# A change to a kernel

A Trainium2 kernel in raw Bass. Each change is traced through the code before it is run; then its result is given, and at the end why.

## The inputs

From the reference program:

~~~python
D_MODEL = 1024
BATCH = 1
SEQ = 512
DEPTH = 2
N_MIXERS = 2
HEAD_DIM = 64
ROPE_THETA = 10000.0
NORM_EPS = 1e-6
NSA_HEADS = 16
NSA_KV_HEADS = 4
CMP_LEN = 32
CMP_STRIDE = 16
CMP_HIDDEN = 256
SLC_LEN = 64
SLC_TOPK = 16
WIN_LEN = 512
FORCE_BONUS = 1e4
SLC_Q_CHUNK = 16
NSA_IN_DIM = NSA_HEADS * HEAD_DIM + 6 * NSA_KV_HEADS * HEAD_DIM + 3 * NSA_HEADS
SWA_HEADS = 16
SWA_KV_HEADS = 2
SWA_WINDOW = 128
SWA_IN_DIM = SWA_HEADS * HEAD_DIM + 2 * SWA_KV_HEADS * HEAD_DIM
Q_BLOCK = 128
D_FF = 2816
CONV_WIDTH = 3
N_A = (DEPTH + 1) // 2
N_B = DEPTH // 2
N_MIXERS_2 = 4
ROPE_THETA_2 = 500000.0
LN_EPS = 1e-5
RMS_EPS = 1e-6
MAX_POS_OFFSET = 4096
DIFF_HEADS = 8
DIFF_HEAD_DIM = 64
FOX_HEADS = 16
FOX_HEAD_DIM = 64
MLA_HEADS = 16
MLA_NOPE = 64
MLA_ROPE = 32
MLA_V = 64
MLA_Q_RANK = 384
MLA_KV_RANK = 256
MOBA_HEADS = 16
MOBA_HEAD_DIM = 64
MOBA_BLOCK = 256
MOBA_TOPK = 3
MOBA_Q_CHUNK = 32
PARTIAL_ROT = 64 // 4
DEEPNORM_ALPHA = (2 * DEPTH) ** 0.25
def setup_inputs(seed=0):
    out = dict(first_inputs(seed))
    for name, value in second_inputs(seed + 1).items():
        if name != "x":
            out[name + "_2"] = value
    return out
def setup_inputs(seed=0):
    import zlib
    import numpy as np
    out = dict(_drawn_inputs(seed))
    spreads = {}
    factors = {'nsa_cmp_pe': 5.905,
     'nsa_gate_b': 3.392,
     'swa_sinks': 2.851,
     'ffn_conv_b': 3.724,
     'norm_mix': 5.32,
     'norm_final': 2.709,
     'diff_lambda_q1_2': 200.0,
     'diff_lambda_q2_2': 8.0,
     'diff_lambda_k2_2': 8.0,
     'diff_subln_g_2': 117.378,
     'ffn_conv_b_2': 8.0,
     'swa_b_o': 8.0,
     'diff_lambda_k1_2': 8.0}
    for name, (base, spread) in spreads.items():
        noise = np.random.default_rng([zlib.crc32(name.encode()), seed]).standard_normal(out[name].shape)
        drawn = base * np.exp(spread * noise) if base else spread * noise
        out[name] = __import__('jax').numpy.asarray(drawn.astype(out[name].dtype))
    for name, factor in factors.items():
        out[name] = (out[name] * factor).astype(out[name].dtype)
    return out
~~~

## The kernel

This version passes the check below. Parts that the changes do not touch are left out, as marked.

~~~python
from contextlib import ExitStack
import numpy as np
import concourse.bass as bass
from concourse import mybir
F32 = mybir.dt.float32
F32R = mybir.dt.float32r
I32 = mybir.dt.int32
ALU = mybir.AluOpType
ACT = mybir.ActivationFunctionType
AX = mybir.AxisListType
P = 128
S = 512
D = 1024
KT = D // P
QT = S // P
# ... lines 16 to 18 left out
FT = FF // P
NCMP = 32
GROUPS = 4
CT = 8
# ... lines 23 to 31 left out
OUT_TILES, GU_TILES, DN_CHUNKS = 8, 2 * FT, FT * KT // CT
# ... lines 33 to 44 left out
NORMS = [("rms", MIX, None), ("rms", FFN, None), ("rms", MIX + 1, None), ("rms", FFN + 1, None),
# ... lines 46 to 49 left out
SC_HALF_PI, SC_BIAS, SC_SINK, SC_LAM, SC_GAIN, SC_EPS, SC_ONE = 0, 1, 9, 25, 32, 34, 36
CAUSAL = dict(
    k0=[0, 0, 0, 0], w=[128, 256, 384, 512], off=[0, 128, 384, 768],
# ... lines 53 to 55 left out
SLIDING = dict(
    k0=[0, 0, 128, 256], w=[128, 256, 256, 256], off=[0, 128, 384, 640],
# ... lines 58 to 71 left out
def chunk_at(kind, part, y=0):
# ... lines 73 to 80 left out
        before = next(z for z in range(8) if sum(CMP_AFTER[:z + 1]) > y)
# ... lines 82 to 88 left out
def proj_bank(x):
    return 6 + x % 2
def bank_at(kind, part, y=0):
    return proj_bank([x for x in ORDER[kind] if x[0] != "cmp"].index((part, y)))
# ... lines 93 to 98 left out
def before(name, kind):
    return sum(TOTALS[name][:LAYERS.index(kind)])
# ... lines 101 to 103 left out
    for kind in LAYERS:
# ... lines 105 to 127 left out
def four_layers(nc, x_in, stream, params, consts, positions, out, forget_rows):
    layers = plan()
    with ExitStack() as ctx:
        def sb(name, shape, dt=F32):
            return ctx.enter_context(nc.sbuf_tensor(name, shape, dt))
        def sem(name):
            return ctx.enter_context(nc.semaphore(name))
        X = sb("X", [P, KT * S])
# ... lines 136 to 142 left out
        WK = sb("WK", [P, 6, S])
# ... lines 144 to 148 left out
        ONE_F = sb("ONE_F", [P, P])
        PR = sb("PR", [P, PARAM_N])
        ST = sb("ST", [P, 5, QT])
        SD = sb("SD", [P, 2, 8 * QT])
        SC = sb("SC", [P, 38])
        GT = sb("GT", [P, 48 * QT])
        NM = sb("NM", [P, 2, 4])
        SM = sb("SM", [P, 2, 4])
# ... lines 157 to 180 left out
        FRH = at("FRH", o + 51200, S, F32R, 16)
        FRL = at("FRL", o + 56320, S, F32R, 16)
# ... lines 183 to 208 left out
        PS = ctx.enter_context(nc.psum_tensor("PS", [P, 8, S], F32))
# ... lines 210 to 217 left out
        chunk_split = sem("chunk_split")
        chunk_used = sem("chunk_used")
        x_updated = sem("x_updated")
        consts_ready = sem("consts_ready")
        angles_ready = sem("angles_ready")
        tables_ready = sem("tables_ready")
# ... lines 224 to 235 stand in the diff
        normed = sem("normed")
        h_hi = sem("h_hi")
# ... lines 238 to 252 left out
        mv_lo = sem("mv_lo")
        padded = sem("padded")
        m_scores = sem("m_scores")
        m_max = sem("m_max")
        m_probs = sem("m_probs")
# ... lines 258 to 267 left out
        out_lo = sem("out_lo")
        forget_read = sem("forget_read")
        forget_act = sem("forget_act")
        forget_dve = sem("forget_dve")
# ... lines 272 to 308 left out
        def tile(buf, t, off=0, n=S, p0=0, p1=P):
            if isinstance(t, int):
                return buf[p0:p1, t * S + off:t * S + off + n]
            return buf[p0:p1, bass.ds(t * S + off, n)]
# ... lines 313 to 316 left out
        class Steps:
            def __init__(self, eng, done):
                self.eng, self.done, self.base, self.k, self.i, self.per = eng, done, 0, 0, None, 0
            def sig(self, ins):
                ins.then_inc(self.done, 1)
                self.k += 1
            def wait(self):
                here = self.base + self.k
                self.eng.wait_ge(self.done, here if self.i is None else self.i * self.per + here)
            def link(self, ins):
                self.sig(ins)
                self.wait()
# ... lines 329 to 337 left out
        def _(sp):
# ... lines 339 to 371 left out
            for t in range(KT):
                sp.wait_ge(normed, 3 * KT + t + 1)
                sp.dma_start(out[:, t * S:(t + 1) * S], tile(X, t)).then_inc(out_landed, 16)
            sp.wait_ge(out_landed, 16 * KT)
        @block.gpsimd
        def _(pool):
            pool.wait_ge(ones_ready, 1)
            def split_one(c, i=0):
# ... lines 380 to 384 left out
                pool.tensor_scalar(hi[:, 32:], raw[:, w, 32:], 1.0, 1.0, ALU.mult, ALU.mult).then_inc(chunk_hi, 1)
                pool.wait_ge(chunk_hi, i * SLOTS + (c + 1))
                pool.tensor_tensor(WL[:, w], raw[:, w], hi.bitcast(F32), ALU.subtract
                                   ).then_inc(chunk_split, 1)
            def split(c, end):
                loops = (end - c) // SLOTS
                if loops > 1:
                    with pool.Fori(0, loops) as i:
                        for y in range(SLOTS):
                            split_one(c + y, i)
                    c += loops * SLOTS
                for c in range(c, end):
                    split_one(c)
# ... lines 398 to 402 left out
            def merged(n, q):
# ... lines 404 to 406 left out
                def scale(m, b):
# ... lines 408 to 413 left out
                def k_rest(u, c):
                    y = u % 2
                    pool.wait_ge(chunk_split, c)
                    pool.wait_ge(k_hi, before("k_hi", kind) + u + 1)
                    pool.tensor_tensor(MKL[0:HD, y, 0], RQ[0:HD, 1], MKH[0:HD, y, 0].bitcast(F32), ALU.subtract)
                    pool.tensor_tensor(MKL[HD:P, y, 1], RQ[HD:P, 1], MKH[HD:P, y, 1].bitcast(F32), ALU.subtract
                                       ).then_inc(k_lo, 1)
                    pool.wait_ge(k_lo, before("k_lo", kind) + u + 1)
                def out_rest(t):
                    pool.wait_ge(out_hi, before("out_hi", kind) + t + 1)
                    pool.tensor_tensor(tile(HL, t), O[:, t], tile(HH, t).bitcast(F32), ALU.subtract
                                       ).then_inc(out_lo, 1)
                split(q["proj_chunk"] + 3, c - 1)
                if kind == "diff":
                    k_rest(0, c - 1)
                split(c - 1, c)
# ... lines 430 to 443 stand in the diff
                        split(min(c + 1, last), min(c + 2, last))
                        if u < 7:
                            k_rest(u + 1, min(c + 2, last))
                    split(min(c + 2, last), min(c + 3, last))
                    c += 3
                if kind == "diff":
                    for t in range(1, 8, 2):
                        pool.wait_ge(post_hi, t + 1)
                        pool.tensor_tensor(tile(HL, t), WK[:, 4 + t % 2], tile(HH, t).bitcast(F32), ALU.subtract
# ... lines 453 to 455 left out
            def grouped(n, q):
# ... lines 457 to 459 left out
                def scale(m):
# ... lines 461 to 471 left out
                def out_rest(t):
                    pool.wait_ge(out_hi, before("out_hi", kind) + t + 1)
                    pool.tensor_tensor(tile(HL, t), O[:, t], tile(HH, t).bitcast(F32), ALU.subtract
                                       ).then_inc(out_lo, 1)
# ... lines 476 to 498 left out
            split(done, N_CHUNKS)
        @block.tensor
        def _(pe):
            def products(w, to, his, los, n_k=CT, start=True, stop=True, k0=0):
                for k in range(n_k):
                    h = WH[:, w, (k0 + k) * P:(k0 + k + 1) * P]
                    l = WL[:, w, (k0 + k) * P:(k0 + k + 1) * P]
                    pe.matmul(to, h, his[k], start=start and k == 0, stop=False)
# ... lines 507 to 518 stand in the diff
            def sums(to, squares):
                for b in range(QT):
                    last = pe.matmul(to(b), squares[:, b * P:(b + 1) * P], ONE_F[:, 0:1], start=True, stop=True)
                return last
# ... lines 523 to 526 left out
            def keep_busy(bank, n):
                for _ in range(n):
                    pe.matmul(PS[:, bank, 0:3 * P], IDR[:], MSK[:].rearrange("p a b -> p (a b)"), start=True, stop=True)
            def norm(k):
                ln = NORMS[k][0] == "ln"
# ... lines 532 to 552 stand in the diff
                ns, ng = len(steps), len(shape["groups"])
                def proj(part, y=0, k0=0, k1=CT):
                    c = c0 + chunk_at(kind, part, y)
                    if k0 == 0:
                        pe.wait_ge(chunk_split, c + 1)
                    last = products(c % SLOTS, PS[:, bank_at(kind, part, y)], h_his[k0:k1], h_los[k0:k1], k1 - k0,
                                    k0 == 0, k1 == CT, k0)
                    if k1 == CT:
                        last.then_inc(chunk_used, 1)
                def turn_v(i):
                    pe.wait_ge(mv_out, before("mv_out", kind) + i + 1)
                    if i >= 2:
                        pe.wait_ge(mv_lo, before("mv_lo", kind) + i - 1)
                    for b in range(QT):
                        last = pe.transpose(PS[:, 4 + i % 2, b * P:(b + 1) * P], WK[:, 4 + i % 2, b * P:(b + 1) * P], IDF[:])
                    last.then_inc(mv_turned, 1)
                def compress(j):
# ... lines 570 to 572 left out
                    pe.wait_ge(chunk_split, c + 1)
# ... lines 574 to 592 left out
                def scores(m):
# ... lines 594 to 597 left out
                    for s, places in enumerate(steps):
                        x = ns * m + s
                        if x >= 3:
                            pe.wait_ge(m_probs, before("m_probs", kind) + x - 2)
                        for t, a in places:
                            w, k0 = shape["w"][t], shape["k0"][t]
# ... lines 604 to 661 left out
                def fill(m):
                    u, i = divmod(m, per)
                    if not nsa:
# ... lines 665 to 668 left out
                        k0, k1 = {13: (0, 2), 14: (2, 4), 15: (4, 5), 16: (5, 6), 17: (6, 7)}.get(m, (0, 0))
# ... lines 670 to 688 left out
                    k0, k1 = {31: (0, 3), 32: (3, 5), 33: (5, 7)}.get(m, (0, 0))
# ... lines 690 to 756 left out
            def merged(n, q, k_norm):
                kind, c0 = q["kind"], q["proj_chunk"]
                fox = kind == "fox"
                def proj(x):
                    pe.wait_ge(chunk_split, c0 + x + 1)
                    products((c0 + x) % SLOTS, PS[:, proj_bank(x)], h_his, h_los).then_inc(chunk_used, 1)
                def turn_v(u):
                    x = 3 * u + (3 if fox else 2)
                    pe.wait_ge(mv_out, before("mv_out", kind) + u + 1)
                    for b in range(QT):
                        last = pe.transpose(PS[:, proj_bank(x), b * P:(b + 1) * P], WK[:, 4 + u % 2, b * P:(b + 1) * P],
                                            IDF[:])
                    last.then_inc(mv_turned, 1)
                def scores(m):
# ... lines 771 to 777 left out
                    for step, bank in enumerate(TILES_OF_BANK):
                        if m:
                            pe.wait_ge(m_probs, before("m_probs", kind) + 3 * (m - 1) + step + 1)
# ... lines 781 to 807 left out
                def values(m):
# ... lines 809 to 812 left out
                    if h == 0:
                        pe.wait_ge(mv_lo, before("mv_lo", kind) + u + 1)
                    waited = 0
                    for j, g, place, width in CAUSAL["blocks"]:
# ... lines 817 to 822 left out
                        if fox:
                            pe.matmul(to, MV[:, y, j, h], ph, start=j == 0, stop=False)
                            last = pe.matmul(to, MV[:, y, j, h], plo, start=False, stop=end)
                        else:
                            pe.matmul(to, MV[:, y, j, 0], ph, start=j == 0, stop=False)
                            pe.matmul(to, MV[:, y, j, 0], plo, start=False, stop=False)
# ... lines 829 to 841 stand in the diff
                            pe.wait_ge(k_lo, before("k_lo", kind) + u + 1)
# ... lines 843 to 848 stand in the diff
                        if more:
# ... lines 850 to 855 stand in the diff
                        turn(2 * u, (2,))
                        if more:
                            pe.wait_ge(q_lo, before("q_lo", kind) + u + 2)
                            proj(3 * u + 6)
# ... lines 860 to 873 stand in the diff
                for u in range(8):
                    more = u < 7
                    if more:
# ... lines 877 to 883 left out
                    if more:
                        pe.wait_ge(mv_lo, before("mv_lo", kind) + u + 1)
# ... lines 886 to 895 left out
                for t in range(8):
                    pe.wait_ge(post_sq, t + 1)
                    sums(lambda b: PS[:, 4, QT * t + b:QT * t + b + 1], WK[:, t % 2]).then_inc(post_sum, 1)
                keep_busy(7, 8)
                for t in range(8):
                    pe.wait_ge(post_diag, t + 1)
                    if t >= 2:
                        pe.wait_ge(post_out, t - 1)
# ... lines 904 to 915 stand in the diff
                c = q["gu_chunk"]
                def pair(f, i, j):
                    for y in range(2):
                        pe.wait_ge(chunk_split, i * 4 + (c + 2 * f + y + 1))
# ... lines 920 to 924 left out
                first_two(c, h_wait(2 * n + 1))
                if n:
                    pe.wait_ge(gated, n * FT)
                for y in range(2, 4):
                    pe.wait_ge(chunk_split, c + y + 1)
# ... lines 930 to 935 left out
                for half in range(2):
# ... lines 937 to 939 left out
                    def down_last(kk):
                        pe.wait_ge(chunk_split, c + kk + 1)
# ... lines 942 to 949 left out
                    def down(kk, i, start, stop):
                        pe.wait_ge(chunk_split, i * 4 + (c + kk + 1))
# ... lines 952 to 980 left out
        def _(act):
            own = Steps(act, act_step)
            def norm(k):
                kind, gain, bias = NORMS[k]
                act.preload_act_table(ACT.Sqrt)
                for t in range(KT):
                    if k == 0:
                        act.wait_ge(x_landed[t // 2], 16)
# ... lines 989 to 1002 stand in the diff
                        return
                    if kind == "ln":
                        act.wait_ge(normed, KT * (k - 5) + t + 1)
                    act.activation(tile(HH, t), normalised(k, t), ACT.Copy).then_inc(h_hi, 1)
                for t in range(KT):
                    act.wait_ge(scaled_x, KT * k + t + 1)
                    if kind == "ln":
                        act.activation(tile(X, t), WK[:, t % 4], ACT.Identity, scale=param("norms", gain * KT + t),
                                       bias=param("norms", bias * KT + t)).then_inc(normed, 1)
# ... lines 1012 to 1017 left out
            def grouped(n, q):
# ... lines 1019 to 1024 left out
                def evac_k(r, part, y):
# ... lines 1026 to 1030 left out
                    else:
                        act.activation(WK[:, r % 2], bank, ACT.Identity, bias=param("b_qkv", 8)).then_inc(k_out[kind], 1)
                def evac_q(u):
# ... lines 1034 to 1038 left out
                    if nsa:
                        act.activation(WK[:, 0], bank, ACT.Copy, scale=0.125).then_inc(q_out[kind], 1)
# ... lines 1041 to 1053 left out
                def evac_v(i, part, y):
# ... lines 1055 to 1059 left out
                    else:
                        act.activation(WK[:, 4], bank, ACT.Identity, bias=param("b_qkv", 9)).then_inc(mv_out, 1)
# ... lines 1062 to 1070 left out
                def cmp_first():
                    act.wait_ge(cmp_done, 1)
                    act.wait_ge(padded, before("padded", kind) + 1)
# ... lines 1074 to 1080 left out
                def exps(m, s):
                    act.wait_ge(m_max, before("m_max", kind) + ns * m + s + 1)
                    b = m % 2
                    for t, a in steps[s]:
                        w, o = shape["w"][t], shape["off"][t]
                        last = act.activation(GP[:, b, o:o + w], PS[:, (ns * m + s) % 3, a:a + w], ACT.Exp,
                                              bias=NM[:, b, t:t + 1], accum_out=SM[:, b, t:t + 1])
# ... lines 1088 to 1115 left out
                def out_first(t):
                    act.wait_ge(m_out, before("m_out", kind) + 2 * t + 2)
                    act.activation(tile(HH, t), O[:, t], ACT.Copy).then_inc(out_hi, 1)
# ... lines 1119 to 1194 left out
            def merged(n, q):
                kind, c0 = q["kind"], q["proj_chunk"]
                fox = kind == "fox"
# ... lines 1198 to 1204 left out
                def plain_q(u):
                    bank, y = tile_of(3 * u + 1), u % 2
                    act.activation(MQ[0:HD, y, 0], bank[0:HD], ACT.Copy, scale=0.125)
                    act.activation(MQ[HD:P, y, 1], bank[HD:P], ACT.Copy, scale=0.125)
                    act.activation(MQ1[0:HD, y, 0], bank[0:HD], ACT.Copy, scale=0.125)
                    act.activation(MQ1[HD:P, y, 1], bank[HD:P], ACT.Copy, scale=0.125).then_inc(q_hi, 1)
# ... lines 1211 to 1221 left out
                def evac_q(u):
# ... lines 1223 to 1225 left out
                    act.activation(WK[:, 0], bank, ACT.Copy, scale=0.125).then_inc(q_out[kind], 1)
# ... lines 1227 to 1241 left out
                def v_first(u):
                    y = u % 2
                    act.wait_ge(mv_turned, before("mv_turned", kind) + u + 1)
                    bank = PS[:, proj_bank(3 * u + (3 if fox else 2))]
                    if fox:
                        to, src = MV[:, y, :, :, 0:HD], bank.rearrange("p (t h d) -> p t h d", t=QT, h=2)
                    else:
                        to, src = MV[:, y, :, 0], bank.rearrange("p (t d) -> p t d", t=QT)
                    act.activation(to, src, ACT.Copy).then_inc(mv_hi, 1)
                def exps(m, b):
                    for step, bank in enumerate(TILES_OF_BANK):
# ... lines 1253 to 1257 left out
                        last.then_inc(m_probs, 1)
# ... lines 1259 to 1273 left out
                def out_first(t):
                    act.wait_ge(m_out, before("m_out", kind) + 2 * t + 2)
                    act.activation(tile(HH, t), O[:, t], ACT.Copy).then_inc(out_hi, 1)
                if fox:
                    bank = tile_of(0)
                    act.activation(WK[0:16, 0], bank[0:16], ACT.Identity, bias=param("b_f", 0, 1, 0, 16)
                                   ).then_inc(forget_read, 1)
                    plain_q(0)
                    act.wait_ge(forget_dve, 1)
                    own.link(act.activation(WK[0:16, 2], WK[0:16, 1], ACT.Exp, scale=-1.0))
                    act.activation(WK[0:16, 3], WK[0:16, 2], ACT.Ln, bias=1.0).then_inc(forget_act, 1)
                    plain_k(0)
                    act.wait_ge(forget_dve, 2)
                    act.dma_start(forget_rows[0], FRH[:].bitcast(F32)).then_inc(rows_landed, 16)
# ... lines 1288 to 1297 stand in the diff
                            turned_first(2 * u - 1, (2,))
                        exps(2 * u, 0)
                        if more:
                            plain_q(u + 1)
                            load_rows(u + 1)
# ... lines 1303 to 1309 stand in the diff
                        turned_first(2 * u, (2,))
                        if more:
# ... lines 1312 to 1324 stand in the diff
                    return
                act.preload_act_table(ACT.Exp)
# ... lines 1327 to 1329 left out
                act.activation(SC[:, SC_LAM + 2:SC_LAM + 4], SC[:, SC_LAM:SC_LAM + 2], ACT.Exp).then_inc(lam_act, 1)
# ... lines 1331 to 1333 left out
                v_first(0)
                for u in range(8):
                    more = u < 7
# ... lines 1337 to 1356 left out
            def feed_forward(n, q):
                c = q["gu_chunk"]
                act.preload_act_table(ACT.Silu)
                with act.Fori(0, FT // 2) as i:
                    for y in range(2):
# ... lines 1362 to 1364 left out
                        act.activation(WK[:, y], PS[:, 2 * y], ACT.Identity, scale=param("conv", cw + 2),
                                       bias=param("conv", cw + 3)).then_inc(conv_first, 1)
# ... lines 1367 to 1373 left out
            for n, q in enumerate(layers):
# ... lines 1375 to 1384 left out
                if q["kind"] == "diff":
                    act.preload_act_table(ACT.Sqrt)
                    act.wait_ge(m_out, before("m_out", "diff") + 8)
                    for t in range(8):
                        if t >= 2:
                            act.wait_ge(post_sum, t - 1)
                        act.activation(WK[:, t % 2], O[:, t], ACT.Square).then_inc(post_sq, 1)
# ... lines 1392 to 1405 left out
        def _(dve):
# ... lines 1407 to 1409 left out
            def split(src, hi, lo):
                own.link(dve.tensor_copy(hi, src))
                return dve.tensor_tensor(lo, src, hi.bitcast(F32), ALU.subtract)
            def diagonals(to, factors):
# ... lines 1414 to 1463 stand in the diff
                        if t >= 4:
                            dve.wait_ge(h_lo[t % 2], KT // 2 * k + (t - 4) // 2 + 1)
                        dve.scalar_tensor_tensor(out=normalised(k, t), in0=tile(X, t),
                                                 scalar=param("norms", gain * KT + t), in1=PS[:, 3],
                                                 op0=ALU.mult, op1=ALU.mult).then_inc(scaled_x, 1)
                        if t % 2:
                            lo(t - 1)
                if kind == "ln" and k < 8:
                    lo(KT - 2)
            def grouped(n, q):
# ... lines 1474 to 1477 left out
                def pad():
                    dve.memset(GKL[HD:P, 0].bitcast(F32), 0.0)
                    dve.memset(GKL[0:HD, 1].bitcast(F32), 0.0).then_inc(padded, 1)
                    dve.wait_ge(padded, before("padded", kind) + 1)
                def rope(src, to, out_of, done, k):
# ... lines 1483 to 1485 left out
                    own.wait()
                    own.link(dve.tensor_tensor(WK[:, 2], WK[:, 2], RS[:], ALU.mult))
                    dve.tensor_tensor(to, WK[:, 3], WK[:, 2], ALU.add).then_inc(done, 1)
# ... lines 1489 to 1507 left out
                def rest_v(i):
                    dve.wait_ge(mv_hi, before("mv_hi", kind) + i + 1)
                    b, v = divmod(i, 2)
                    dve.tensor_tensor(GV[:, b, :, 2 * v:2 * v + 2, HD:P],
                                      PS[:, 4 + i % 2].rearrange("p (t h d) -> p t h d", t=QT, h=2),
                                      GV[:, b, :, 2 * v:2 * v + 2, 0:HD].bitcast(F32), ALU.subtract).then_inc(mv_lo, 1)
# ... lines 1514 to 1678 left out
            def merged(n, q):
                kind = q["kind"]
                fox = kind == "fox"
                def pad():
                    dve.memset(MKL[HD:P, :, 0].bitcast(F32), 0.0)
                    last = dve.memset(MKL[0:HD, :, 1].bitcast(F32), 0.0)
                    if fox:
                        dve.memset(MQ1[HD:P, :, 0].bitcast(F32), 0.0)
                        own.link(dve.memset(MQ1[0:HD, :, 1].bitcast(F32), 0.0))
# ... lines 1688 to 1706 stand in the diff
                    dve.scalar_tensor_tensor(out=MQ[HD:P, y, 0], in0=bank[0:HD], scalar=0.125,
                                             in1=MQ[0:HD, y, 0].bitcast(F32), op0=ALU.mult, op1=ALU.subtract)
# ... lines 1709 to 1714 stand in the diff
                    dve.tensor_tensor(MKL[0:HD, y, 0], bank[0:HD], MKH[0:HD, y, 0].bitcast(F32), ALU.subtract)
                    dve.tensor_tensor(MKL[HD:P, y, 1], bank[HD:P], MKH[HD:P, y, 1].bitcast(F32), ALU.subtract
                                      ).then_inc(k_lo, 1)
                def rope(u, y, out_of, done):
                    dve.wait_ge(out_of, u + 1)
                    src = WK[:, y]
                    own.sig(dve.tensor_tensor(WK[:, 3], src, RC[:], ALU.mult))
                    own.sig(dve.stream_shuffle(WK[:, 2], src, swap8))
                    own.wait()
                    own.link(dve.tensor_tensor(WK[:, 2], WK[:, 2], RS[:], ALU.mult))
                    dve.tensor_tensor(RQ[:, y], WK[:, 3], WK[:, 2], ALU.add).then_inc(done, 1)
# ... lines 1726 to 1738 left out
                def v_rest(u):
# ... lines 1740 to 1747 left out
                    dve.tensor_tensor(to, src, hi.bitcast(F32), ALU.subtract).then_inc(mv_lo, 1)
# ... lines 1749 to 1755 left out
                def factor(m, b, done):
                    dve.wait_ge(m_probs, before("m_probs", kind) + 3 * m + 3)
                    dve.reciprocal(RR[:, b], SM[:, b]).then_inc(m_factor, done)
                def mix(u):
                    dve.wait_ge(m_probs, before("m_probs", kind) + 6 * u + 6)
# ... lines 1761 to 1765 left out
                    for t in range(QT):
                        a, w = CAUSAL["off"][t], CAUSAL["w"][t]
                        last = dve.scalar_tensor_tensor(out=PC[:, a:a + w], in0=MP[:, 1, a:a + w], scalar=RR[:, 1, t:t + 1],
                                                        in1=MP[:, 0, a:a + w], op0=ALU.mult, op1=ALU.add)
                    last.then_inc(m_mixed, 1)
                def turned_rest(m, gs):
                    for g in gs:
                        place, width = CAUSAL["groups"][g][1], TURN_WIDTH[g]
                        dve.wait_ge(m_hi, before("m_hi", kind) + 3 * m + g + 1)
                        dve.tensor_tensor(MTL[:, place:place + width], PS[:, TURN_BANK[g], 0:width],
                                          MTH[:, place:place + width].bitcast(F32), ALU.subtract).then_inc(m_lo, 1)
                def total(m):
# ... lines 1778 to 1788 stand in the diff
                        if u:
                            turned_rest(2 * u - 1, (2,))
                        maxima(2 * u, 0)
                        factor(2 * u, 0, 1)
                        if more:
                            plain_q(u + 1)
# ... lines 1795 to 1800 left out
                        if more:
# ... lines 1802 to 1804 left out
                        if more:
                            v_rest(u + 1)
# ... lines 1807 to 1812 stand in the diff
                rest_q(0)
                v_rest(0)
                for u in range(8):
                    more = u < 7
# ... lines 1817 to 1821 left out
                    if more:
# ... lines 1823 to 1832 left out
            def lambdas():
# ... lines 1834 to 1836 left out
                dve.tensor_reduce(SC[:, SC_LAM:SC_LAM + 2], prod, AX.X, ALU.add).then_inc(lam_dve, 1)
# ... lines 1838 to 1843 left out
            def sub_norm():
                dve.wait_ge(post_root, 1)
                own.link(dve.reciprocal(SD[:, 1], SD[:, 0]))
                for t in range(9):
                    if t < 8:
                        diagonals(WK[:, 2 + t % 2], SD[:, 1, QT * t:QT * t + QT]).then_inc(post_diag, 1)
# ... lines 1850 to 1855 left out
                    dve.scalar_tensor_tensor(out=WK[:, 4 + x % 2], in0=O[:, x], scalar=SC[:, SC_GAIN:SC_GAIN + 1],
                                             in1=PS[:, 5 + x % 2], op0=ALU.mult, op1=ALU.mult).then_inc(post_out, 1)
# ... lines 1858 to 1866 left out
            def out_project(n, q):
                c = q["out_chunk"]
                for t in range(OUT_TILES):
# ... lines 1870 to 1876 left out
                    last.then_inc(x_updated, 1)
# ... lines 1878 to 1993 left out
def tiles(w, n_k):
    k, m = w.shape
    pad = -m % P
# ... lines 1997 to 2006 left out
def place_heads(w, kind, width=HD):
# ... lines 2008 to 2016 left out
    for kind in LAYERS:
# ... lines 2018 to 2113 left out
~~~

## The check

Each version is built for the chip and then run in the instruction-level simulator with its race detector on. The run must end, and the outputs must be finite and agree with the reference within bounds. A version can fail by a data race, a semaphore race, a deadlock, NaN or inf, wrong values, a read of memory that it has not written, or a refusal by the build. The simulator fills memory that was never written with NaN and refuses most reads of bytes that still belong to an earlier tile.

## Change 1, to the kernel above

~~~diff
--- before.py
+++ after.py
@@ -224,12 +224,10 @@
         squared = sem("squared")
         added = sem("added")
         x_added = sem("x_added")
-        mean_diag = sem("mean_diag")
+        mean_sq = sem("mean_sq")
         variances = sem("variances")
         summed = sem("summed")
         rooted = sem("rooted")
-        diag_ready = sem("diag_ready")
-        scale_ready = sem("scale_ready")
         means_ready = sem("means_ready")
         centred = sem("centred")
         scaled_x = sem("scaled_x")
@@ -430,14 +428,17 @@
                 for u in range(8):
                     split(min(c, last), min(c + 1, last))
                     if kind == "fox":
+                        if u == 7:
+                            for t in range(3):
+                                out_rest(t)
                         scale(2 * u, 0)
                         split(min(c + 1, last), min(c + 2, last))
                         if u == 7:
-                            for t in range(3):
+                            for t in range(3, 6):
                                 out_rest(t)
                         scale(2 * u + 1, 1)
                         if u == 7:
-                            for t in range(3, 8):
+                            for t in range(6, 8):
                                 out_rest(t)
                     else:
                         scale(u, 0)
@@ -507,12 +508,12 @@
                     pe.matmul(to, h, los[k], start=False, stop=False)
                     last = pe.matmul(to, l, his[k], start=False, stop=stop and k == n_k - 1)
                 return last
-            def first_two(c, wait, banks=(0, 1), k0=0, k1=CT):
+            def first_two(c, wait, banks=(0, 1), k0=0, k1=CT, ys=(0, 1)):
                 if k0 == 0:
-                    pe.wait_ge(chunk_split, c + 2)
+                    pe.wait_ge(chunk_split, c + ys[-1] + 1)
                 for k in range(k0, k1):
                     wait(k)
-                    for y in range(2):
+                    for y in ys:
                         last = products((c + y) % SLOTS, PS[:, banks[y]], [h_his[k]], [h_los[k]], 1, k == 0, k == CT - 1, k)
                         if k == CT - 1:
                             last.then_inc(chunk_used, 1)
@@ -532,21 +533,20 @@
                 if k:
                     pe.wait_ge(x_updated, KT * (k - 1) + 4)
                     keep_busy(7, 12)
+                def spread(bank, x, start):
+                    return pe.matmul(PS[:, bank], ONE_F[:], x, start=start, stop=not start)
                 if ln:
-                    pe.wait_ge(x_added, (KT - 1) * (k - 4))
-                    sums(lambda b: PS[:, 4 + b, 1:2], WK[:, 5])
-                pe.wait_ge(added, (KT - 1) * (k + 1))
-                sums(lambda b: PS[:, 4 + b, 0:1], WK[:, 4]).then_inc(summed, 1)
-                if k:
-                    keep_busy(0, 6)
+                    pe.wait_ge(x_added, (KT - 2) * (k - 4))
+                    spread(4, WK[:, 5], True)
+                pe.wait_ge(added, (KT - 2) * (k + 1))
+                spread(5, WK[:, 4], True)
                 if ln:
-                    pe.wait_ge(mean_diag, k - 4)
-                    pe.matmul(PS[:, 2], ONE_F[:], WK[:, 0], start=True, stop=True).then_inc(means_ready, 1)
-                    keep_busy(0, 4)
-                pe.wait_ge(diag_ready, k + 1)
-                pe.matmul(PS[:, 3], ONE_F[:], WK[:, 5], start=True, stop=True).then_inc(scale_ready, 1)
+                    pe.wait_ge(x_updated, KT * k)
+                    spread(4, tile(X, KT - 1), False).then_inc(means_ready, 1)
+                pe.wait_ge(squared, KT * (k + 1))
+                spread(5, WK[:, 1], False).then_inc(summed, 1)
                 if 0 < k < 8:
-                    keep_busy(0, 18 if ln else 12)
+                    keep_busy(7, 22 if ln else 14)
             def grouped(n, q, k_norm):
                 kind, c0, nsa = q["kind"], q["proj_chunk"], q["kind"] == "nsa"
                 maps, steps, shape, per = MAPS[kind], SCORE_STEPS[kind], SHAPE[kind], PER_PAIR[kind]
@@ -829,13 +829,11 @@
                             last = pe.matmul(to, MV[:, y, j, 1], ph, start=False, stop=end)
                     last.then_inc(m_av, 1)
                 first_two(c0, h_wait(k_norm), (proj_bank(0), proj_bank(1)))
-                pe.wait_ge(padded, before("padded", kind) + 1)
                 if fox:
                     pe.wait_ge(forget_read, 1)
                     proj(2)
                     pe.wait_ge(q_lo, before("q_lo", kind) + 1)
                     proj(3)
-                    turn_v(0)
                     for u in range(8):
                         more = u < 7
                         if more:
@@ -843,6 +841,9 @@
                             proj(3 * u + 4)
                         if u:
                             turn(2 * u - 1, (2,))
+                        else:
+                            turn_v(0)
+                            pe.wait_ge(padded, before("padded", kind) + 1)
                         scores(2 * u)
                         if u:
                             values(2 * u - 1)
@@ -850,6 +851,7 @@
                             pe.wait_ge(mv_lo, before("mv_lo", kind) + u + 1)
                             proj(3 * u + 5)
                         else:
+                            pe.wait_ge(mv_lo, before("mv_lo", kind) + 8)
                             out_first(q, 0, 3)
                         turn(2 * u, (0, 1))
                         scores(2 * u + 1)
@@ -860,14 +862,20 @@
                         else:
                             out_first(q, 3, 6)
                         values(2 * u)
+                        if not more:
+                            pe.wait_ge(m_probs, before("m_probs", kind) + 48)
+                            out_first(q, 0, 2, (2,))
                         turn(2 * u + 1, (0, 1))
                         if more:
                             turn_v(u + 1)
-                    out_first(q, 6, 7)
+                    out_first(q, 2, 6, (2,))
                     turn(15, (2,))
+                    out_first(q, 6, 7, (0, 1, 2))
                     values(15)
-                    out_first(q, 7, 8)
+                    keep_busy(1, 12)
+                    out_first(q, 7, 8, (0, 1, 2))
                     return
+                pe.wait_ge(padded, before("padded", kind) + 1)
                 pe.wait_ge(k_out[kind], 1)
                 proj(2)
                 turn_v(0)
@@ -904,12 +912,15 @@
                     pe.matmul(PS[:, 5 + t % 2], ONE_F[:], WK[:, 2 + t % 2], start=True, stop=True
                               ).then_inc(post_scale, 1)
                 first_two(q["out_chunk"], lambda k: pe.wait_ge(post_lo[k % 2], k // 2 + 1))
-            def out_first(q, k0, k1):
-                first_two(q["out_chunk"], lambda k: pe.wait_ge(out_lo, before("out_lo", q["kind"]) + k + 1), (proj_bank(0), proj_bank(1)), k0, k1)
+            def out_first(q, k0, k1, ys=(0, 1)):
+                first_two(q["out_chunk"], lambda k: pe.wait_ge(out_lo, before("out_lo", q["kind"]) + k + 1),
+                          (proj_bank(0), proj_bank(1), 0), k0, k1, ys)
             def out_project(n, q):
                 c = q["out_chunk"]
-                for t in range(2, OUT_TILES):
-                    pe.wait_ge(x_updated, 2 * KT * n + t - 1)
+                three = q["kind"] in ("fox",)
+                for t in range(3 if three else 2, OUT_TILES):
+                    if t != 3 or not three:
+                        pe.wait_ge(x_updated, 2 * KT * n + t - 1)
                     pe.wait_ge(chunk_split, c + t + 1)
                     products((c + t) % SLOTS, PS[:, t % 2], h_his, h_los).then_inc(chunk_used, 1)
             def feed_forward(n, q):
@@ -989,14 +1000,16 @@
                     else:
                         act.wait_ge(x_updated, KT * (k - 1) + t + 1)
                     if t >= 2:
-                        act.wait_ge(added, (KT - 1) * k + max(t - 2, 1))
+                        act.wait_ge(added, (KT - 2) * k + max(t - 2, 1))
                     act.activation(WK[:, t % 2], tile(X, t), ACT.Square).then_inc(squared, 1)
                 if kind == "ln":
+                    act.wait_ge(means_ready, k - 4)
+                    act.activation(WK[:, 2], PS[:, 4], ACT.Square, scale=1.0 / D).then_inc(mean_sq, 1)
                     act.wait_ge(variances, k - 4)
-                    act.activation(ST[:, 0], ST[:, 3], ACT.Sqrt, bias=SC[:, SC_EPS + 1:SC_EPS + 2]).then_inc(rooted, 1)
+                    act.activation(PS[:, 2], WK[:, 3], ACT.Sqrt, bias=SC[:, SC_EPS + 1:SC_EPS + 2]).then_inc(rooted, 1)
                 else:
                     act.wait_ge(summed, k + 1)
-                    act.activation(ST[:, 0], PS[:, 4:8, 0], ACT.Sqrt, bias=SC[:, SC_EPS:SC_EPS + 1], scale=1.0 / D
+                    act.activation(PS[:, 2], PS[:, 5], ACT.Sqrt, bias=SC[:, SC_EPS:SC_EPS + 1], scale=1.0 / D
                                    ).then_inc(rooted, 1)
                 def hi(t):
                     if k == 8:
@@ -1288,10 +1301,10 @@
                     act.dma_start(forget_rows[1], FRL[:].bitcast(F32)).then_inc(rows_landed, 16)
                     evac_v(0)
                     act.preload_act_table(ACT.Exp)
-                    v_first(0)
                     act.wait_ge(padded, before("padded", kind) + 1)
                     act.wait_ge(rows_landed, 32)
                     load_rows(0)
+                    v_first(0)
                     for u in range(8):
                         more = u < 7
                         if u:
@@ -1303,7 +1316,7 @@
                         if u:
                             part(2 * u - 1)
                         if not more:
-                            for t in range(3):
+                            for t in range(3, 6):
                                 out_first(t)
                         turned_first(2 * u, (0, 1))
                         exps(2 * u + 1, 1)
@@ -1312,13 +1325,14 @@
                             plain_k(u + 1)
                             evac_v(u + 1)
                         else:
-                            for t in range(3, 6):
-                                out_first(t)
+                            out_first(6)
                         part(2 * u)
                         turned_first(2 * u + 1, (0, 1))
                         if more:
                             v_first(u + 1)
-                    out_first(6)
+                        if u == 6:
+                            for t in range(3):
+                                out_first(t)
                     turned_first(15, (2,))
                     part(15)
                     out_first(7)
@@ -1414,50 +1428,47 @@
                 return dve.tensor_tensor(to.rearrange("p (b c) -> p b c", b=QT), IDF[:].unsqueeze(1).to_broadcast([P, QT, P]),
                                          factors.unsqueeze(2).to_broadcast([P, QT, P]), ALU.mult)
             def accumulate(k, t):
-                if t == 0:
+                if t == 0 or t == KT - 1:
                     return
                 if NORMS[k][0] == "ln":
                     dve.wait_ge(x_updated, KT * (k - 1) + t + 1)
                     if t > 1:
-                        dve.wait_ge(x_added, (KT - 1) * (k - 5) + t - 1)
+                        dve.wait_ge(x_added, (KT - 2) * (k - 5) + t - 1)
                     dve.tensor_tensor(WK[:, 5], WK[:, 5] if t > 1 else tile(X, 0), tile(X, t), ALU.add
                                       ).then_inc(x_added, 1)
                 dve.wait_ge(squared, KT * k + t + 1)
                 if t > 1:
-                    dve.wait_ge(added, (KT - 1) * k + t - 1)
+                    dve.wait_ge(added, (KT - 2) * k + t - 1)
                 dve.tensor_tensor(WK[:, 4], WK[:, 4] if t > 1 else WK[:, 0], WK[:, t % 2], ALU.add
                                   ).then_inc(added, 1)
             def norm(k):
                 kind, gain, bias = NORMS[k]
+                def centre(t):
+                    dve.scalar_tensor_tensor(out=tile(X, t), in0=PS[:, 4], scalar=-1.0 / D, in1=tile(X, t),
+                                             op0=ALU.mult, op1=ALU.add).then_inc(centred, 1)
                 if kind == "ln":
+                    dve.wait_ge(means_ready, k - 4)
+                    centre(0)
+                    dve.wait_ge(mean_sq, k - 4)
                     dve.wait_ge(summed, k + 1)
-                    own.link(dve.tensor_scalar(ST[:, 2], PS[:, 4:8, 1], 1.0 / D, None, ALU.mult))
-                    own.link(dve.tensor_tensor(ST[:, 4], ST[:, 2], ST[:, 2], ALU.mult))
-                    own.link(dve.scalar_tensor_tensor(out=ST[:, 3], in0=PS[:, 4:8, 0], scalar=1.0 / D, in1=ST[:, 4],
+                    own.link(dve.scalar_tensor_tensor(out=WK[:, 3], in0=PS[:, 5], scalar=1.0 / D, in1=WK[:, 2],
                                                       op0=ALU.mult, op1=ALU.subtract))
-                    dve.tensor_scalar(ST[:, 3], ST[:, 3], 0.0, None, ALU.max).then_inc(variances, 1)
-                    diagonals(WK[:, 0], ST[:, 2]).then_inc(mean_diag, 1)
-                    dve.wait_ge(means_ready, k - 4)
+                    dve.tensor_scalar(WK[:, 3], WK[:, 3], 0.0, None, ALU.max).then_inc(variances, 1)
+                    centre(1)
                 dve.wait_ge(rooted, k + 1)
-                own.link(dve.reciprocal(ST[:, 1], ST[:, 0]))
-                diagonals(WK[:, 5], ST[:, 1]).then_inc(diag_ready, 1)
-                def centre(t):
-                    dve.tensor_tensor(tile(X, t), tile(X, t), PS[:, 2], ALU.subtract).then_inc(centred, 1)
+                own.link(dve.reciprocal(PS[:, 3], PS[:, 2]))
                 def lo(t):
                     dve.wait_ge(h_hi, KT * k + t + 1)
                     dve.tensor_tensor(tile(HL, t), normalised(k, t), tile(HH, t).bitcast(F32), ALU.subtract
                                       ).then_inc(h_lo[0], 1)
-                if kind == "ln":
-                    centre(0)
-                dve.wait_ge(scale_ready, k + 1)
                 for t in range(KT):
                     if kind == "ln":
                         if t >= 4:
                             dve.wait_ge(normed, KT * (k - 5) + t - 3)
                         dve.wait_ge(centred, KT * (k - 5) + t + 1)
                         dve.tensor_tensor(WK[:, t % 4], tile(X, t), PS[:, 3], ALU.mult).then_inc(scaled_x, 1)
-                        if t < KT - 1:
-                            centre(t + 1)
+                        if t < KT - 2:
+                            centre(t + 2)
                         if t % 2 == 0 and t and k < 8:
                             lo(t - 2)
                     else:
@@ -1688,19 +1699,6 @@
                         dve.memset(MQ1[HD:HD + 2, :, 0].bitcast(F32), 1.0)
                         last = dve.memset(MQ1[0:2, :, 1].bitcast(F32), 1.0)
                     last.then_inc(padded, 1)
-                def forget():
-                    dve.wait_ge(forget_read, 1)
-                    z = WK[0:16, 0]
-                    dve.scalar_tensor_tensor(out=WK[0:16, 1], in0=z, scalar=-1.0, in1=z, op0=ALU.mult, op1=ALU.max
-                                             ).then_inc(forget_dve, 1)
-                    dve.wait_ge(forget_dve, 1)
-                    own.sig(dve.tensor_scalar(z, z, 0.0, None, ALU.min))
-                    dve.wait_ge(forget_act, 1)
-                    own.sig(dve.memset(WK[0:16, 1], 1.0))
-                    own.wait()
-                    own.link(dve.tensor_tensor(z, WK[0:16, 3], z, ALU.subtract))
-                    own.link(dve.tensor_tensor_scan(WK[0:16, 2], WK[0:16, 1], z, 0.0, ALU.mult, ALU.add))
-                    split(WK[0:16, 2], FRH[:], FRL[:]).then_inc(forget_dve, 1)
                 def plain_q(u):
                     bank, y = PS[:, proj_bank(3 * u + 1)], u % 2
                     dve.wait_ge(q_hi, before("q_hi", kind) + u + 1)
@@ -1709,6 +1707,20 @@
                     dve.scalar_tensor_tensor(out=MQ[0:HD, y, 1], in0=bank[HD:P], scalar=0.125,
                                              in1=MQ[HD:P, y, 1].bitcast(F32), op0=ALU.mult, op1=ALU.subtract
                                              ).then_inc(q_lo, 1)
+                def forget():
+                    dve.wait_ge(forget_read, 1)
+                    z = WK[0:16, 0]
+                    dve.scalar_tensor_tensor(out=WK[0:16, 1], in0=z, scalar=-1.0, in1=z, op0=ALU.mult, op1=ALU.max
+                                             ).then_inc(forget_dve, 1)
+                    dve.wait_ge(forget_dve, 1)
+                    own.sig(dve.tensor_scalar(z, z, 0.0, None, ALU.min))
+                    plain_q(0)
+                    dve.wait_ge(forget_act, 1)
+                    own.sig(dve.memset(WK[0:16, 1], 1.0))
+                    own.wait()
+                    own.link(dve.tensor_tensor(z, WK[0:16, 3], z, ALU.subtract))
+                    own.link(dve.tensor_tensor_scan(WK[0:16, 2], WK[0:16, 1], z, 0.0, ALU.mult, ALU.add))
+                    split(WK[0:16, 2], FRH[:], FRL[:]).then_inc(forget_dve, 1)
                 def plain_k(u):
                     bank, y = PS[:, proj_bank(3 * u + 2)], u % 2
                     dve.wait_ge(k_hi, before("k_hi", kind) + u + 1)
@@ -1778,11 +1790,10 @@
                     a, z = HD * (m % 2), HD * (m % 2) + HD
                     dve.wait_ge(m_part, before("m_part", kind) + m + 1)
                     dve.tensor_tensor(O[a:z, m // 2], PS[a:z, AV_BANK], WK[a:z, 2], ALU.add).then_inc(m_out, 1)
-                pad()
                 if fox:
                     forget()
-                    plain_q(0)
                     plain_k(0)
+                    pad()
                     v_rest(0)
                     for u in range(8):
                         more = u < 7
@@ -1807,6 +1818,7 @@
                     turned_rest(15, (2,))
                     total(15)
                     return
+                pad()
                 lambdas()
                 rope_k(0)
                 rope_q(0)
~~~

### Trace

1. Hunks in order.
- Semaphores: `mean_sq` replaces `mean_diag`; `diag_ready` and `scale_ready` are gone.
- Pool fox, u=7: out_rest 0-2, 3-5 and 6-7 are placed before scale(14), after split/scale(14), and after scale(15).
- PE `first_two` gains `ys`.
- PE norm: ones-matmul `spread` into banks 4 and 5; counts become KT-2; keep_busy moves from bank 0 to 7.
- PE fox: turn_v(0) and the padded wait move; out tile 2 accumulates early in bank 0; keep_busy(1, 12) is added.
- PE out_project: fox starts at t=3, which has no x_updated wait.
- ACT norm: `mean_sq` square of PS4 into WK2; Sqrt writes PS2.
- ACT fox: v_first(0) moves after load_rows(0); out_first is split over u=6 and u=7.
- DVE: accumulate skips t=7; the norm uses PS4, PS5, PS2, PS3; plain_q(0) goes inside forget; pad comes later.

2. Norm counts. accumulate now runs for t=1..6, six increments per norm. ACT waits `(KT - 2) * k + max(t - 2, 1)`: t=2 and t=3 wait for add 1, which read WK0 and WK1. t=4 waits for add 2, which read WK0. t=7 waits for add 5, which read WK1. So both square buffers are free when overwritten. PE waits 6(k+1) adds, then squared 8(k+1), and `spread(5, WK[:, 1], False)` takes square 7, which sits in WK1. For ln, sums of tiles 0..6 are in WK5 and tile 7 comes from X after x_updated 8k. Each tile is counted once.

3. Accumulation bits: spread 4 starts with start=True, then 5 with start=True, then each gets one start=False. They are separate banks, so neither start clears the other's bits. A ones matmul gives the column sum on all 128 partitions, matching the [P, 512] operands.

4. Does centre(0) overwrite X0 under a reader? DVE waited for squared through t=6 in accumulate, so ACT's Square of X0 and X1 has completed. The x_added read of X0 is waited on by later adds. X7 is centred only after `dve.wait_ge(rooted, k + 1)`, which follows summed and all squares. centred is waited before each scaled_x; t=0 and t=1 are covered by centre(0) and centre(1), and t=2..7 by `centre(t + 2)` up to t=5. Eight increments per ln norm.

5. Variance: ACT writes WK2 and signals mean_sq; DVE waits mean_sq and summed before reading. The clamped WK3 is signalled by variances, then ACT writes PS2 and signals rooted. `own.link(dve.reciprocal(PS[:, 3], PS[:, 2]))` makes PS3 complete before use. All PSUM outputs are fp32, and each DVE instruction has one PSUM tensor input. A wait closes each of these.

6. Bank 4 in ln: DVE centre(0) and ACT Square both start after means_ready and read PS4, and nothing orders them. PSUM in the Trainium skill states that ACT and VectorE reads of one bank and quadrant collide, reads against reads included. Is this a failure here? The bytes are read only, so it is no byte race; whether the simulator reports two reads of a bank is not shown. It stays an open risk.

7. Old contents of banks 2 to 5: summed follows all squares and therefore all x_updated for this half, so writes to 2 and 3 are late enough. Banks 4 and 5 are written after six adds. The existing keep_busy(7, 12) at four updates indicates bank 7 is free then; the lines placing the down outputs are left out. Bank 5 was formerly written after one more add, so its freedom rests partly on those lines.

8. Fox prologue. proj(2) goes to bank 6 after forget_read, proj(3) to bank 7 after q_lo 1. In u=0, proj(4) goes to bank 6 after k_lo 1, then turn_v(0) writes bank 7 after mv_out 1. proj(5) waits mv_lo 1. scores(0) comes after the padded wait. ACT needs forget_dve 2; DVE's forget needs q_hi 1 for plain_q(0), and ACT issues plain_q(0) before waiting on forget_dve. No cycle. pad writes the halves of MKL and MQ1 that plain_q and plain_k do not write, and ACT waits padded before load_rows.

9. HH overwrite at u=6: ACT out_first(0..2) follows v_first(7), which waits mv_turned 8. PE issues turn_v(7) after proj(24), the last reader of HH and HL; the Trainium skill's TensorE page says matmuls complete in program order. Pool writes HL after out_hi, so the same chain covers it.

10. Bank 6/7 reuse: out_first(q, 0, 3) follows `pe.wait_ge(mv_lo, before("mv_lo", kind) + 8)`, so v_rest(7) has read bank 6. out_lo 3 comes from Pool before scale(14), and out_lo 6 before scale(15). ACT supplies out_hi 3 at the end of u=6, then 6 before turned_first(14, (0, 1)), and 7 after exps(15, 1). These match PE's order.

11. Bank 0: `wait_ge(m_probs, ... + 48)` is 3*16, so every exps has finished with banks 0-2. scores(m+1) writes all three without a wait on turn readers, so turn banks lie elsewhere. Tile 2 gets k 0-1, 2-5, 6, 7: each once. keep_busy(1, 12) touches a free bank. In out_project, t=3 uses bank 1, while t=1 was in bank 7, so the missing wait is harmless. t=4 waits for 3 updates, which frees bank 0. chunk_used still rises in chunk order.

12. Chunk out+2: PE waits `c + ys[-1] + 1` = out+3 before values(15). Pool's out_rest(7) needs out_hi 8, hence values(15). The split must therefore precede out_rest(6..7). Fox has 25 projection chunks. If Pool's loop starts at proj+4, then at u=7 it splits out+0, out+1, and out+2 only after out_rest(7): a deadlock. If it starts at proj+5 or more, out+2 is split before scale(15). The lines setting `c` and `last` are left out. `split(q["proj_chunk"] + 3, c - 1)` is empty for proj+4, which suggests a larger start, and the `min(..., last)` calls suggest the loop runs beyond its need. It is not settled by the printed lines.

13. Weighing: no printed line shows a certain fault. The riskiest new access is bank 0's early output tile, closed against readers by the m_probs 48 wait. Residual risks are the chunk-split deadlock in step 12 and the two readers of bank 4 in step 6. The forecast is a pass.

Verdict before the run: it passes the check (chance of passing: 66 in 100).

### Result

The version failed with a data race.

~~~text
PsumBankConflict: PSUM bank conflict (core 0): Activation READ(PS) and the earlier DVE READ(PS) both use PSUM bank 4, partitions 0-31, and nothing orders them: the earlier instruction is DVE instruction #1383 and engine Activation is only synchronized with DVE instructions through #1382.
Prior Instruction I-16832 : DVE TensorScalarPtr wait:S[means_ready]>=1 out=[dt.float32@X_set:[[4096, 128], [1, 512]]] in=[dt.float32@PS_set+2048:[[4096, 128], [1, 512]], -0.0009765625, dt.float32@X_set:[[4096, 128], [1, 512]]] op0=AluOpType.mult reverse0=False op1=AluOpType.add reverse1=False apply_transpose=False is_tensor_scalar_addr=False is_scalar_tensor_tensor=True is_tensor_tensor_scan=False negate_second_output=False  update:S[centred]++1
Current Instruction I-13698 : ACT Activation wait:S[means_ready]>=1 out=[dt.float32@WK_set+1024:[[3072, 128], [1, 512]]] in=[dt.float32@PS_set+2048:[[4096, 128], [1, 512]], 0, 0.0009765625, 0] func=ActivationFunctionType.Square  update:S[mean_sq]++1
~~~

## Trying a fix

Step 6 found this: DVE #1383 is `centre(0)` and the Activation is the `mean_sq` Square, both reading PS bank 4 after `means_ready` >= 1, with ACT synchronized only through #1382. A repair can order these reads; DVE's existing `mean_sq` wait does so if it precedes `centre(0)`.

~~~diff
--- before.py
+++ after.py
@@ -1449,6 +1449,6 @@
                 if kind == "ln":
                     dve.wait_ge(means_ready, k - 4)
+                    dve.wait_ge(mean_sq, k - 4)
                     centre(0)
-                    dve.wait_ge(mean_sq, k - 4)
                     dve.wait_ge(summed, k + 1)
                     own.link(dve.scalar_tensor_tensor(out=WK[:, 3], in0=PS[:, 5], scalar=1.0 / D, in1=WK[:, 2],
~~~

`mean_sq` rises when ACT's Square completes, so `centre(0)` and every later `centre` read bank 4 after it. No count changes, and the Square needs nothing from `centre(0)`, so no cycle arises; ACT's next PSUM access is bank 2. The remaining risk is a fault that this one hid, chiefly the fox chunk order of step 12, whose loop start is left out. A pass is more likely than not. Chance of passing: 80 in 100.

The patched version passed the check.

The run confirms that ordering the two bank 4 reads clears the race, and the fault that the forecast feared behind it did not show; the patched version was not run on a chip. This is a cure by real ordering. It gives up the overlap of `centre(0)` with ACT's Square. The `means_ready` wait left on DVE is now redundant, since ACT passed its own before raising `mean_sq`. No printed line calls for the same mend elsewhere.

## Why change 1 failed

The rule is on the Trainium skill's page on PSUM: two engines must not use one bank and quadrant together, reads against reads included. Before change 1, in the printed lines of an "ln" norm, only DVE read the sums in bank 4; ACT took its Sqrt input from `ST[:, 3]` in SBUF. A chip would likely be harmed whenever the reads overlap (not run): that page reports `PSUM_COLLISION` and mostly wrong data for colliding readers.

The trace in hindsight. Step 6 reached the exact pair: "both start after means_ready and read PS4, and nothing orders them". It also cited the page that counts reads against reads, then left the pair as a risk because "whether the simulator reports two reads of a bank is not shown". That left open that the check might be laxer than the chip rule. With that rule, the two equal `means_ready` waits, and no other order between the reads, made a failure the better forecast.

Step 5's ending "A wait closes each of these" holds for the WK2, WK3, PS2 and PS3 handoffs that it lists; bank 4's two readers are not among them. Step 13 is false in saying that no printed line shows a certain fault, and it ranked bank 0's early tile above bank 4.

Step 7 singled out bank 5 as written one add earlier; in an "ln" norm bank 4 is too, since its first matmul now follows 6 rather than 7 `x_added` increments. The conditional deadlock of step 12 did not occur: the patched version keeps those fox lines and passed.

To carry over. When a change makes two engines access one PSUM bank and quadrant, whichever columns they touch, check that a chain of waits orders one access after the other's completion. Two unordered reads by different engines are a conflict even though no byte is written.
